# A change to a kernel

A Trainium2 kernel in raw Bass. Each change is traced through the code before it is run; then its result is given, and at the end why.

## The inputs

From the reference program:

~~~python
D_MODEL = 1024
BATCH = 1
SEQ = 128
DEPTH = 2
DEC_BATCH = 1
DEC_SEQ = 256
PAST_LEN = 128
GRID_W = 64
D_CONV = D_MODEL // 4
D_HYENA = D_MODEL // 4
D_ATTN = D_MODEL - D_CONV - D_HYENA
DIFF_DK = 64
N_HEADS = D_ATTN // (2 * DIFF_DK)
DIFF_DV = 2 * DIFF_DK
IN_COLS = 2 * D_CONV + 3 * D_HYENA + 3 * D_ATTN
CONV_WIDTH = 31
SHORT_WIDTH = 3
HYENA_ORDER = 2
HYENA_EMB = 17
HYENA_BANDS = (HYENA_EMB - 1) // 2
HYENA_HIDDEN = 64
HYENA_MIN_DECAY = math.log(1e-2) / 1.5
HYENA_MAX_DECAY = math.log(1e-2) / 0.3
N_EXPERTS = 64
TOP_K = 8
N_GROUPS = 8
TOPK_GROUPS = 4
GROUP_SCORE_TOP = 2
D_EXPERT = 256
D_SHARED = 256
ROUTED_SCALE = 2.5
EXPERT_BLOCK = 128
Q_BLOCK = 128
ROPE_BASE = 10000.0
EPS = 1e-6
N_MOD = 6
kernel_name = 'diff_hymba_flow_step'
~~~

The reference program's inputs, by name, type and shape:

~~~text
x_prompt: float32 [1, 128, 1024]
x_sample: float32 [1, 256, 1024]
cache_k: float32 [1, 2, 4, 128, 128]
cache_v: float32 [1, 2, 4, 128, 128]
c: float32 [1, 1024]
c_ctx: float32 [1024]
w_mod: float32 [2, 1024, 6144]
b_mod: float32 [2, 6144]
g_pre_mix: float32 [2, 1024]
g_post_mix: float32 [2, 1024]
g_pre_ffn: float32 [2, 1024]
g_post_ffn: float32 [2, 1024]
w_in: float32 [2, 1024, 2816]
w_out: float32 [2, 1024, 1024]
conv_w: float32 [2, 31, 256]
conv_b: float32 [2, 256]
conv_ln_g: float32 [2, 256]
conv_ln_b: float32 [2, 256]
hy_short_w: float32 [2, 3, 768]
hy_short_b: float32 [2, 768]
hy_w1: float32 [2, 17, 64]
hy_b1: float32 [2, 64]
hy_w2: float32 [2, 64, 64]
hy_b2: float32 [2, 64]
hy_freq: float32 [2, 64]
hy_w3: float32 [2, 64, 1024]
hy_bias: float32 [2, 2, 256]
lam_q1: float32 [2, 64]
lam_k1: float32 [2, 64]
lam_q2: float32 [2, 64]
lam_k2: float32 [2, 64]
subln_g: float32 [2, 128]
router_w: float32 [2, 1024, 64]
router_b: float32 [2, 64]
exp_w_gate: float32 [2, 64, 1024, 256]
exp_w_up: float32 [2, 64, 1024, 256]
exp_w_down: float32 [2, 64, 256, 1024]
sh_w_gate: float32 [2, 1024, 256]
sh_w_up: float32 [2, 1024, 256]
sh_w_down: float32 [2, 256, 1024]
~~~

## The kernel

This version passes the check below. Parts that the changes do not touch are left out, as marked.

~~~python
import math
from contextlib import ExitStack
import concourse.bass as bass
from concourse import mybir
F32 = mybir.dt.float32
F32R = mybir.dt.float32r
ALU = mybir.AluOpType
ACT = mybir.ActivationFunctionType
AX = mybir.AxisListType.X
P = 128
DM = 1024
KD = DM // P
DEPTH = 2
NT = 3
TOK = NT * P
# ... lines 16 to 22 left out
CAW = CBW - CW + 1
NE = 64
DE = 256
EPS = 1e-6
NMOD = 12
NCH = NMOD + 3 + 3 + 2
SLOTS = 3
CHW = 4096
EXW = 3 * KD * DE
NPC = 6
# ... lines 33 to 57 left out
    def sig(self, ins, sem):
        ins.then_inc(sem, 1)
        self.n[id(sem)] = self.n.get(id(sem), 0) + 1
    def wait(self, sem, back=0):
# ... lines 62 to 66 left out
def build(nc, I, O):
    lam_init = [0.8 - 0.6 * math.exp(-0.3 * l) for l in range(DEPTH)]
    with ExitStack() as ctx:
        def sb(name, shape, dt=F32, c=ctx):
            return c.enter_context(nc.sbuf_tensor(name, shape, dt))
        X = sb("X", [P, NT, DM])
        with ExitStack() as ht:
# ... lines 74 to 81 stand in the diff
        PR = sb("PR", [P, NPAR])
        COND = sb("COND", [P, KD, 2])
        MODC = sb("MODC", [P, 6, KD, 2])
        ASC = sb("ASC", [P, 2, KD, 2])
        GC = sb("GC", [P, 2, KD, 2])
        ST = sb("ST", [P, 64])
        HALF = sb("HALF", [P, 4])
# ... lines 89 to 94 stand in the diff
            RW = sb("RW", [P, 6, RWW], c=mx)
            CO = sb("CO", [P, 6, TOK], c=mx)
            CB = sb("CB", [P, 2, CBW], c=mx)
            CA = sb("CA", [P, 2, CAW], c=mx)
            SG = sb("SG", [P, 2, TOK], c=mx)
            KS = sb("KS", [P, NT, 2, 2, 256], c=mx)
            QT = sb("QT", [P, NH, TOK], c=mx)
            KT = sb("KT", [P, NH, 512], c=mx)
            VC = sb("VC", [P, NH, P], c=mx)
# ... lines 104 to 111 stand in the diff
            WDL = sb("WDL", [P, 2, 2, 512], F32R, c=me)
            EH = sb("EH", [P, 2, KD, P], F32R, c=me)
            EL = sb("EL", [P, 2, KD, P], F32R, c=me)
            AH = sb("AH", [P, 2, P], F32R, c=me)
            AL = sb("AL", [P, 2, P], F32R, c=me)
            SEL_ = sb("SELT", [P, NT, P], F32R, c=me)
            RHE = sb("RHE", [P, NT, 4], F32R, c=me)
            RH = sb("RH", [P, NT, NE, 2], F32R, c=me)
# ... lines 120 to 126 left out
        GSC = RSM[:, 0:24].rearrange("p (t g) -> p t g", t=NT)
        CM1 = RSM[:, 24:88].rearrange("p (i j) -> p i j", i=8)
        CM2 = RSM[:, 88:152].rearrange("p (i j) -> p i j", i=8)
# ... lines 130 to 135 stand in the diff
        PS = [ctx.enter_context(nc.psum_tensor(f"PS{i}", [P, 512], F32)) for i in range(8)]
        def cst(name, rows=P):
            a, b = CONST[name]
            return CST[0:rows, a:b]
        def par(name, rows=P):
            a, b = PAR[name]
            return PR[0:rows, a:b]
        ident = cst("ident")
        CN = CB[:, :, :].rearrange("p a b -> p (a b)")[:, 0:2 * TOK].rearrange("p (c n) -> p c n", c=2)
# ... lines 145 to 151 left out
        FEATS, W1 = PR[64:81, w3a:w3a + TOK], PR[64:81, w3a + TOK:w3a + TOK + 64]
# ... lines 153 to 166 left out
        def piece(q, b):
            if q < 4:
                ks = slice(2 * q, 2 * q + 2)
                return (rawgu[b][:, ks], WGH[:, ks, :].rearrange("p k (w f) -> p k w f", w=2),
                        WGL[:, ks, :].rearrange("p k (w f) -> p k w f", w=2))
            return rawdn[b][:, q - 4], WDH[:, q - 4], WDL[:, q - 4]
        sems = {}
        def sem(name):
            if name not in sems:
                sems[name] = ctx.enter_context(nc.semaphore(name))
            return sems[name]
        const_in, par_in, ctx_in, kv_out, y_out = map(
            sem, ("const_in", "par_in", "ctx_in", "kv_out", "y_out"))
        chunk_in = [sem(f"chunk_in{i}") for i in range(SLOTS)]
        class Mix:
            def __init__(self, l):
# ... lines 183 to 188 stand in the diff
                self.sh_gu = sem(f"sh_gu_{l}")
                self.sh_at = sem(f"sh_at_{l}")
                self.sh_dn = sem(f"sh_dn_{l}")
                self.sh_sig = sem(f"sh_sig_{l}")
                self.sh_a1 = sem(f"sh_a1_{l}")
# ... lines 194 to 217 stand in the diff
             "pe_hid", "pe_filt", "pe_spec", "mod_used", "pe_grow", "pe_hT", "pe_u", "pe_ztr", "pe_zspec",
             "pe_conv", "pe_ln", "pe_qk", "pe_S", "pe_PT", "pe_O", "pe_OT", "pe_y", "pe_rt", "pe_tk",
             "pe_pos"))
        (a_hid, a_spec, a_cond, a_lam, a_grow, a_ss, a_hT, a_u, a_zt, a_ln, a_qk, a_exp, a_PT, a_oss, a_OT,
         a_yss, a_rt, a_tk) = map(sem, (
             "a_hid", "a_spec", "a_cond", "a_lam", "a_grow", "a_ss", "a_hT", "a_u", "a_zt", "a_ln", "a_qk",
             "a_exp", "a_PT", "a_oss", "a_OT", "a_yss", "a_rt", "a_tk"))
        (d_cond, d_fr, d_arg, d_filt, d_mod, d_ms, d_xn, d_hT, d_u, d_cv, d_sc, d_rope, d_ln, d_zs, d_gate,
         d_max, d_P, d_oms, d_on, d_yms, d_x, d_rt, d_tk, d_pos, d_res, d_lam) = map(sem, (
             "d_cond", "d_fr", "d_arg", "d_filt", "d_mod", "d_ms", "d_xn", "d_hT", "d_u", "d_cv", "d_sc",
             "d_rope", "d_ln", "d_zs", "d_gate", "d_max", "d_P", "d_oms", "d_on", "d_yms", "d_x", "d_rt", "d_tk",
             "d_pos", "d_res", "d_lam"))
        p_half, p_pad, p_pow = map(sem, ("p_half", "p_pad", "p_pow"))
        K_FILT, K_MOD, K_AU, K_DU, K_CV, K_SC, K_ROPE, K_LN, K_ZS, K_GATE, K_P, K_RT, K_POS = (
# ... lines 232 to 244 left out
        def _(sp):
            def chunk(l, i):
# ... lines 247 to 249 left out
                elif j < NMOD:
                    sp.wait_ge(mod_used, NMOD * l + j + 1)
                elif j < NMOD + 3:
                    sp.wait_ge(pe_u, 19 * l + min(4 * (j - NMOD + 1), 10))
                else:
                    sp.wait_ge(pe_u, 19 * l + 10 + 3 * (j - NMOD - 2))
                if i < NMOD:
                    src = I["wmod"][l, i]
                elif i < NMOD + 3:
                    src = I["wfm"][l, :, (i - NMOD) * CHW:min((i - NMOD + 1) * CHW, 10 * DM)]
                elif i < NMOD + 6:
                    src = I["wtm"][l, i - NMOD - 3]
                else:
                    src = I["wo"][l, i - NMOD - 6]
                s = i % SLOTS
                sp.dma_start(RING[:, s * CHW:s * CHW + src.shape[-1]], src).then_inc(chunk_in[s], 16)
            def expert(m, b, gate, up, down):
                sp.dma_start(raw[b][:, 0:2048], gate).then_inc(m.raw_in[b], 16)
                sp.dma_start(raw[b][:, 2048:4096], up).then_inc(m.raw_in[b], 16)
# ... lines 269 to 276 stand in the diff
            sp.dma_start(X[:, :, :], I["x"]).then_inc(const_in, 16)
            for l in range(DEPTH):
                for i in range(SLOTS):
                    chunk(l, i)
                if l > 0:
                    sp.wait_ge(d_x, 6 * l)
                sp.dma_start(KT[:, :, P:2 * P], I["ck"][l]).then_inc(ctx_in, 16)
                sp.dma_start(VC[:, :, :], I["cv"][l]).then_inc(ctx_in, 16)
                for i in range(SLOTS, NCH):
                    chunk(l, i)
                for c, out in ((1, "ok"), (2, "ov")):
                    sp.wait_ge(a_u, K_AU * l + au(10 + 3 * c))
                    sp.dma_start(O[out][0, l].rearrange("h s d -> s h d"),
                                 QKV[:, 0, 512 * c:512 * c + 512].rearrange("p (h d) -> p h d", h=NH)).then_inc(kv_out, 16)
                sp.wait_ge(pe_y, 6 * (l + 1))
                m = mixes[l]
                expert(m, 0, I["sh_w_gate"][l].rearrange("(p k) n -> p (k n)", p=P),
                       I["sh_w_up"][l].rearrange("(p k) n -> p (k n)", p=P),
# ... lines 295 to 320 stand in the diff
            own.do(nc.gpsimd.memset(HALF[:, :], -0.5), p_half)
# ... lines 322 to 327 stand in the diff
                own.sig(nc.gpsimd.memset(CB[:, :, :], 0.0), p_pad)
                own.sig(nc.gpsimd.memset(RW[:, :, :], 0.0), p_pad)
                power(d_ms, 2 * l + 1, 3, 3)
                for u in range(NUN):
# ... lines 332 to 337 stand in the diff
            def mod_chunk(l, i):
                s = i % SLOTS
# ... lines 340 to 344 left out
                for k in range(KD):
                    for c in range(4):
                        col = (sec * KD + k) * 2
                        mm = nc.tensor.matmul(PS[0][:, col:col + 2], w[:, c, k, :], COND[:, 4 * hf + c, :],
                                              start=(i == 0 and k == 0 and c == 0), stop=(i == NMOD - 1),
                                              skip_group_check=True)
                mm.then_inc(mod_used, 1)
            def spectra(l, q):
# ... lines 353 to 356 left out
                for part, f in ((0, FA), (1, FB)):
                    if q == 0:
                        w = cst("cf1" if part == 0 else "sf1")
# ... lines 360 to 375 left out
            def to_features(l, r):
                pe.wait_ge(d_xn, 6 * l + 3 * r + 3)
                for k in range(KD):
# ... lines 379 to 383 left out
                    for t in range(NT):
                        dst = PS[4 + k % 2][:, 0:P] if t == 0 else PS[k % 4][:, t * P:(t + 1) * P]
                        mm = nc.tensor.transpose(dst, XNK[:, t, k, :], ident)
# ... lines 387 to 395 left out
            def gate_up(m, q, b):
                for k in (2 * q, 2 * q + 1):
                    nc.tensor.matmul(PS[6][:, :], EH[:, b, k, :], WGH[:, k, :], start=(k == 0), stop=False)
                    nc.tensor.matmul(PS[6][:, :], EH[:, b, k, :], WGL[:, k, :], start=False, stop=False)
                    mm = nc.tensor.matmul(PS[6][:, :], EL[:, b, k, :], WGH[:, k, :], start=False, stop=(k == KD - 1))
                return mm
            def down(hf, dst):
                for j in range(2):
                    nc.tensor.matmul(dst, AH[:, j, :], WDH[:, hf, j, :], start=(j == 0), stop=False)
# ... lines 405 to 410 stand in the diff
                    pe.wait_ge(m.sh_el, t + 1)
                    if t == 0:
                        pe.wait_ge(a_rt, l + 1)
                    for q in range(4):
                        pe.wait_ge(m.w_split, q + 1)
                        mm = gate_up(m, q, t % 2)
                    mm.then_inc(m.sh_gu, 1)
                    if t == 0:
                        pe.wait_ge(d_rt, K_RT * (l + 1))
                        for a in range(NT + 1):
                            n = min(a + 1, NT)
                            for c in range(n):
                                w = cst("before") if c == a else cst("mean")
                                mm = nc.tensor.matmul(PS[7][:, a * NE:(a + 1) * NE], w, SELM[:, c, :],
                                                      start=(c == 0), stop=(c == n - 1))
                        mm.then_inc(pe_pos, 1)
                        pe.wait_ge(d_pos, K_POS * (l + 1))
                    pe.wait_ge(m.sh_act, t + 1)
                    for j in range(2):
                        mm = nc.tensor.transpose(PS[7][:, j * P:(j + 1) * P], ACTV.rearrange("p (q j) -> p j q", j=2)[:, j, :], ident)
# ... lines 431 to 521 stand in the diff
                        a_round(NE * r)
            for l in range(DEPTH):
                pe.wait_ge(const_in, 32)
                pe.wait_ge(par_in, 16 * (l + 1))
                if l > 0:
                    pe.wait_ge(d_x, 6 * l)
                nc.tensor.matmul(PS[7][0:64, 0:TOK], W1, FEATS, start=True, stop=True).then_inc(pe_hid, 1)
                mod_chunk(l, 0)
                pe.wait_ge(a_hid, 2 * l + 1)
                nc.tensor.matmul(PS[7][0:64, 0:TOK], par("w2", 64), HID[:, 3, :], start=True, stop=True).then_inc(pe_hid, 1)
                mod_chunk(l, 1)
                pe.wait_ge(a_hid, 2 * l + 2)
                for t in range(NT):
# ... lines 535 to 537 left out
                    for half in range(2):
                        mm = nc.tensor.matmul(PS[b + half][:, :], HID[:, 4, t * P:(t + 1) * P],
                                              par("w3", 64)[:, half * 512:(half + 1) * 512], start=True, stop=True)
# ... lines 541 to 594 left out
                for o in range(2):
# ... lines 596 to 605 left out
                    for q in range(NT):
                        for part in range(2):
                            dst = PS[q][:, part * 256:(part + 1) * 256]
# ... lines 609 to 632 left out
                for i in range(NUN + 2):
# ... lines 634 to 664 left out
                    if i >= 2:
# ... lines 666 to 669 left out
                        nc.tensor.transpose(PS[6][:, 0:P], ON[:, u % 2, :], ident).then_inc(pe_OT, 1)
# ... lines 671 to 693 left out
                for t in range(NT):
                    for hf in range(2):
# ... lines 696 to 698 left out
                        mm.then_inc(pe_tk, 1)
                mixture_pe(l)
        @block.scalar
        def _(act):
            own = Own(act)
            sc = nc.scalar
# ... lines 705 to 717 left out
            def features(l, r):
                for k in range(KD):
                    act.wait_ge(pe_hT, 8 * (2 * l + r) + k + 1)
                    own.sig(sc.activation(HT[:, k, 0:P], PS[4 + k % 2][:, 0:P], ACT.Identity,
                                          bias=MODC[:, 3 * r, k, 0:1], scale=ASC[:, r, k, 0:1]), a_hT)
            def y_squares(l, r, ready):
                for t in range(NT):
                    for hf in range(2):
                        ready(t, hf)
                        own.sig(sc.activation(SCR[:, 0:512], PS[2 * t + hf][:, :], ACT.Square,
                                              accum_out=ST[:, 6 + 2 * t + hf:7 + 2 * t + hf]), a_yss)
                        own.wait(a_yss)
            def mixture_act(l):
                m = mixes[l]
                def raws(b, n):
                    act.wait_ge(m.raw_in[b], n)
                def rnd(q, b):
                    src, high, _ = piece(q, b)
                    sc.activation(high, src, ACT.Copy).then_inc(m.w_round, 1)
                def tokens(t):
                    if t == 2:
                        act.wait_ge(m.sh_gu, 1)
                    sc.activation(EH[:, t % 2, :, :], HT[:, :, t * P:(t + 1) * P], ACT.Copy).then_inc(m.sh_eh, 1)
                own.wait(a_hT)
                tokens(0)
                raws(0, 48)
# ... lines 744 to 752 stand in the diff
                for t in range(NT):
                    act.wait_ge(m.sh_gu, t + 1)
                    if t == 0:
                        act.wait_ge(d_pos, K_POS * (l + 1))
                    else:
                        act.wait_ge(m.sh_a1, t)
                    sc.activation(SGM, PS[6][:, 0:DE], ACT.Sigmoid).then_inc(m.sh_sig, 1)
                    if t == 0:
                        tokens(2)
                    act.wait_ge(m.sh_at, t + 1)
                    if t > 0:
# ... lines 764 to 787 stand in the diff
                        if hf == 0 and prev:
                            act.wait_ge(m.sc_done, E)
                        sc.activation(YH[:, hf * 512:(hf + 1) * 512], PS[6 + hf][:, :], ACT.Copy).then_inc(m.a_y, 1)
                        if nxt:
                            rnd(4 + hf, b)
                def a_round(E0, half):
# ... lines 794 to 801 stand in the diff
                        step(2 * i + E0, 0, 48 * i + (48 * half + 96))
                        step(2 * i + (E0 + 1), 1, 48 * i + (48 * half + 96))
                    step(E0 + (NE - 2), 0, 48 * half + (48 * (NE // 2 - 1) + 96))
                    step(E0 + (NE - 1), 1, None, nxt=False)
                    act.wait_ge(m.sc_done, E0 + NE)
                act.wait_ge(m.sh_dn, NT)
                a_round(0, 0)
                with act.If(rounds > 1):
                    with act.Fori(1, rounds) as r:
                        a_round(NE * r, NE // 2 * r)
            act.wait_ge(const_in, 32)
            own.sig(sc.activation(COND[:, :, :].rearrange("p k c -> p (k c)"), cst("cond"), ACT.Sigmoid), a_cond)
            for l in range(DEPTH):
                act.wait_ge(par_in, 16 * (l + 1))
                squares(l, 0)
                for n in range(2):
                    act.wait_ge(d_arg, 8 * l + 4 * (n + 1))
                    own.sig(sc.activation(HID[:, 3 + n, :], HID[:, 2, :], ACT.Sin, scale=2 * math.pi), a_hid)
                act.wait_ge(d_fr, 5 * (l + 1))
                own.sig(sc.activation(ST[:, 34:36], ST[:, 32:34], ACT.Exp), a_lam)
# ... lines 822 to 890 left out
                def y_ready(t, hf):
# ... lines 892 to 904 left out
        def _(dve):
# ... lines 906 to 919 left out
            def residual(l, r):
# ... lines 921 to 926 left out
                for t in range(NT):
                    c = 0 if t == 0 else 1
                    for hf in range(2):
                        cols = slice(hf * 512, (hf + 1) * 512)
# ... lines 931 to 962 left out
            def slots(l):
                for c in range(NT):
# ... lines 965 to 967 left out
                    do(v.tensor_copy(RHE[:, c, 2:3], cst("tokid")[:, c:c + 1]), d_pos)
                    do(v.tensor_scalar(RHE[:, c, 3:4], cst("tokid")[:, c:c + 1], 0.0, None, ALU.mult), d_pos)
                dve.wait_ge(pe_pos, l + 1)
                before = PS[7][:, 0:NT * NE].rearrange("p (t e) -> p t e", t=NT)
                do(v.scalar_tensor_tensor(out=POS, in0=before, scalar=256.0, in1=SELM, op0=ALU.mult, op1=ALU.mult), d_pos)
                do(v.tensor_tensor(POS, POS, SELM, ALU.add), d_pos)
                do(v.tensor_scalar(POS, POS, -1.0, None, ALU.add), d_pos)
                do(v.tensor_reduce(RSM[:, 190:191], PS[7][:, NT * NE:(NT + 1) * NE], AX, ALU.max), d_pos)
                do(v.tensor_scalar(RSM[:, 191:192], RSM[:, 190:191], P / 256.0, 1.0, ALU.is_gt, ALU.add), d_pos)
                do(v.tensor_scalar(RSM[:, 192:193], RSM[:, 190:191], 2 * P / 256.0, RSM[:, 191:192], ALU.is_gt, ALU.add), d_pos)
                do(v.tensor_copy(NRD[:, :], RSM[:, 192:193]), d_pos)
            def mixture_dve(l):
                m = mixes[l]
                def split(n, q, b):
                    dve.wait_ge(m.w_round, n)
                    src, high, low = piece(q, b)
                    v.tensor_tensor(low, src, high.bitcast(F32), ALU.subtract).then_inc(m.w_split, 1)
                def tokens(t):
                    dve.wait_ge(m.sh_eh, t + 1)
                    v.tensor_tensor(EL[:, t % 2, :, :], HT[:, :, t * P:(t + 1) * P], EH[:, t % 2, :, :].bitcast(F32),
                                    ALU.subtract).then_inc(m.sh_el, 1)
                dve.wait_ge(kv_out, 32 * (l + 1))
# ... lines 990 to 1001 stand in the diff
                slots(l)
                for t in range(NT):
# ... lines 1004 to 1008 left out
                        tokens(2)
                    dve.wait_ge(m.sh_ah, t + 1)
# ... lines 1011 to 1076 stand in the diff
                               cst("cond"), ALU.mult), d_cond)
            for l in range(DEPTH):
                dve.wait_ge(par_in, 16 * (l + 1))
# ... lines 1080 to 1084 left out
                do(v.tensor_reduce(ST[:, 32:34], FW[:, 0:P].rearrange("p (a b) -> p a b", a=2), AX, ALU.add), d_fr)
                for n in range(2):
# ... lines 1087 to 1089 left out
                    do(v.tensor_scalar(HID[:, 0, :], PS[7][0:64, 0:TOK], FRS[:, 0:1], FRS[:, 1 + n:2 + n], ALU.mult, ALU.add), d_arg)
                    do(v.tensor_scalar(HID[:, 1, :], HID[:, 0, :], MAGIC, -MAGIC, ALU.add, ALU.add), d_arg)
                    do(v.tensor_tensor(HID[:, 2, :], HID[:, 0, :], HID[:, 1, :], ALU.subtract), d_arg)
                    do(v.tensor_scalar(HID[:, 2, :], HID[:, 2, :], 0.4999999, -0.4999999, ALU.min, ALU.max), d_arg)
                dve.wait_ge(a_lam, l + 1)
                do(v.tensor_scalar(ST[:, 36:37], ST[:, 34:35], ST[:, 35:36], lam_init[l], ALU.subtract, ALU.add), d_lam)
                win = cst("win").rearrange("p (t n) -> p t n", t=NT)
                win0 = cst("win0").rearrange("p (t n) -> p t n", t=NT)
# ... lines 1098 to 1125 left out
                for w in range(CW):
                    for c in range(2):
                        src = CB[:, c, w:w + CAW]
# ... lines 1129 to 1140 left out
                for w in range(3):
                    for c in range(6):
                        for first, n, off in ((0, P, 0), (P, 256, P + 1)):
                            src = RW[:, c, off + w:off + w + n]
                            dst = CO[:, c, first:first + n]
# ... lines 1146 to 1148 left out
                                sig(v.tensor_scalar(dst, src, sw[:, c, 0:1], par("sb")[:, c:c + 1], ALU.mult, ALU.add), d_sc)
# ... lines 1150 to 1189 left out
                def z_gate(o):
                    for c in range(2):
# ... lines 1192 to 1195 left out
                        dst = z if o == 0 else YT[:, 2 + c, :]
# ... lines 1197 to 1249 left out
def _constants():
    import numpy as np
    c = {"ident": np.eye(P), "mean": np.full((P, P), 1.0 / 256), "tri": np.tile((np.arange(8)[None] < np.arange(8)[:, None]).reshape(1, 64), (P, 1))}
# ... lines 1253 to 1273 left out
    c["iota"] = np.tile(np.arange(TOK), (P, 1))
# ... lines 1275 to 1277 left out
    pos = np.arange(256)
# ... lines 1279 to 1344 left out
~~~

## The check

Each version is built for the chip and then run in the instruction-level simulator with its race detector on. The run must end, and the outputs must be finite and agree with the reference within bounds. A version can fail by a data race, a semaphore race, a deadlock, NaN or inf, wrong values, a read of memory that it has not written, or a refusal by the build. The simulator fills memory that was never written with NaN and refuses most reads of bytes that still belong to an earlier tile. The race detector takes semaphore waits and drains, with what follows from them, as order. Queue order serves between TensorE's matmuls and transposes, except in the row-tile case below; on another engine it does not order a compute instruction's write after an earlier compute instruction's read, whatever the distance. It also counts as data races, when nothing orders them, two engines on one PSUM bank and 32-partition quadrant, reads included; two matmuls from different row tiles of one tiling mode into one bank and quadrant; and two Pool instructions in which different Q7 cores both read or both write the same 16 partitions, the cores being counted from each operand's start partition. A wait on an engine's compute instruction covers its earlier compute instructions. Most reads of SBUF or PSUM bytes last written under another tensor's name are refused, padding included.

## Change 1, to the kernel above

~~~diff
--- before.py
+++ after.py
@@ -74,8 +74,8 @@
             HT = sb("HT", [P, KD, TOK], c=ht)
         YH = sb("YH", [P, DM], F32R)
         YL = sb("YL", [P, DM], F32R)
-        SCAT = sb("SCAT", [P, TOK], F32R)
-        sb("FILL", [P, KD * TOK - 2 * DM - TOK])
+        SCAT = sb("SCAT", [P, 2, TOK], F32R)
+        sb("unused", [P, KD * TOK - 2 * DM - 2 * TOK])
         RING = sb("RING", [P, SLOTS * CHW])
         GROW = sb("GROW", [P, 2, DM])
         CST = sb("CST", [P, NCONST])
@@ -89,6 +89,8 @@
         SCR = sb("SCR", [P, 1088])
         RSM = sb("RSM", [P, 200])
         NRD = sb("NRD", [P, 1], mybir.dt.int32)
+        IDX = sb("IDX", [P, 2], mybir.dt.int32)
+        h_rows = nc.dram_tensor("h_rows", [TOK, DM], F32, kind="Internal").ap()
         with ExitStack() as mx:
             QKV = sb("QKV", [P, NT, 3 * 512], c=mx)
             YT = sb("YT", [P, 8, TOK], c=mx)
@@ -104,8 +106,8 @@
             YS = sb("YS", [P, NT, 2, 256], c=mx)
             ON = sb("ON", [P, 2, P], c=mx)
         with ExitStack() as me:
-            TH = sb("TH", [P, NT, KD, P], F32R, c=me)
-            TL = sb("TL", [P, NT, KD, P], F32R, c=me)
+            HTOK = sb("HTOK", [P, NT, DM], c=me)
+            XG = sb("XG", [P, 2, DM], c=me)
             WGH = sb("WGH", [P, KD, 512], F32R, c=me)
             WGL = sb("WGL", [P, KD, 512], F32R, c=me)
             WDH = sb("WDH", [P, 2, 2, 512], F32R, c=me)
@@ -130,6 +132,7 @@
         RNK, PEN, TOP = RSM[:, 152:160], RSM[:, 160:168], RSM[:, 168:176]
         SUM = RSM[:, 176:178]
         LST = RSM[:, 180:188].rearrange("p (b c) -> p b c", b=2)
+        PCOL = RSM[:, 194:197]
         POS = RS3
         ACTV = SCR[:, 192:448]
         SGM = SCR[:, 448:704]
@@ -183,6 +186,7 @@
                 self.raw_in = [sem(f"raw_in{b}_{l}") for b in range(2)]
                 self.w_round = sem(f"w_round_{l}")
                 self.w_split = sem(f"w_split_{l}")
+                self.w_split4 = sem(f"w_split4_{l}")
                 self.pe_piece = sem(f"pe_piece_{l}")
                 self.sh_eh = sem(f"sh_eh_{l}")
                 self.sh_el = sem(f"sh_el_{l}")
@@ -194,24 +198,28 @@
                 self.sh_act = sem(f"sh_act_{l}")
                 self.sh_ah = sem(f"sh_ah_{l}")
                 self.sh_al = sem(f"sh_al_{l}")
-                self.d_sel = sem(f"d_sel_{l}")
-                self.pe_fill = sem(f"pe_fill_{l}")
-                self.ev_fill = sem(f"ev_fill_{l}")
+                self.h_out = sem(f"h_out_{l}")
+                self.p_shift = sem(f"p_shift_{l}")
+                self.p_rhe = sem(f"p_rhe_{l}")
+                self.p_sel = sem(f"p_sel_{l}")
+                self.p_scat = sem(f"p_scat_{l}")
+                self.rows_in = sem(f"rows_in_{l}")
                 self.pe_list = sem(f"pe_list_{l}")
-                self.pe_at = sem(f"pe_at_{l}")
+                self.d_lcp = sem(f"d_lcp_{l}")
+                self.d_lw = sem(f"d_lw_{l}")
+                self.d_list = sem(f"d_list_{l}")
+                self.pe_rows = sem(f"pe_rows_{l}")
+                self.a_eh = sem(f"a_eh_{l}")
+                self.d_el = sem(f"d_el_{l}")
                 self.a_sig = sem(f"a_sig_{l}")
                 self.d_a1 = sem(f"d_a1_{l}")
                 self.d_act = sem(f"d_act_{l}")
+                self.pe_at = sem(f"pe_at_{l}")
                 self.a_h = sem(f"a_h_{l}")
                 self.d_al = sem(f"d_al_{l}")
-                self.d_list = sem(f"d_list_{l}")
-                self.d_scat = sem(f"d_scat_{l}")
                 self.a_y = sem(f"a_y_{l}")
                 self.y_ready = sem(f"y_ready_{l}")
                 self.sc_done = sem(f"sc_done_{l}")
-                self.d_shift = sem(f"d_shift_{l}")
-                self.d_rhe = sem(f"d_rhe_{l}")
-                self.d_lcp = sem(f"d_lcp_{l}")
         mixes = [Mix(l) for l in range(DEPTH)]
         (pe_hid, pe_filt, pe_spec, mod_used, pe_grow, pe_hT, pe_u, pe_ztr, pe_zspec, pe_conv, pe_ln, pe_qk,
          pe_S, pe_PT, pe_O, pe_OT, pe_y, pe_rt, pe_tk, pe_pos) = map(sem, (
@@ -269,8 +277,9 @@
                 sp.dma_start(raw[b][:, 4096:6144], down).then_inc(m.raw_in[b], 16)
             def row(w, l, e):
                 return w[l, bass.ds(e, 1)].rearrange("a (p k) n -> p (a k n)", p=P)
-            def routed(m, l, e, b, seen):
-                sp.wait_ge(m.w_split, seen)
+            def routed(m, l, e, b, before):
+                sp.wait_ge(m.w_split, (NPC - 1) * before)
+                sp.wait_ge(m.w_split4, before)
                 expert(m, b, row(I["exp_w_gate"], l, e), row(I["exp_w_up"], l, e), row(I["exp_w_down"], l, e))
             sp.dma_start(CST[:, :], I["consts"]).then_inc(const_in, 16)
             sp.dma_start(PR[:, :], I["par"][0]).then_inc(par_in, 16)
@@ -295,26 +304,33 @@
                        I["sh_w_down"][l].rearrange("(p k) n -> p (k n)", p=P))
                 sp.wait_ge(m.w_split, 1)
                 expert(m, 1, row(I["exp_w_gate"], l, 0), row(I["exp_w_up"], l, 0), row(I["exp_w_down"], l, 0))
+                for t in range(NT):
+                    sp.wait_ge(a_tk, 3 * l + t + 1)
+                    sp.wait_ge(d_tk, 3 * l + t + 1)
+                    sp.dma_start(h_rows[t * P:(t + 1) * P], HTOK[:, t, :]).then_inc(m.h_out, 16)
+                routed(m, l, 1, 0, 1)
                 sp.wait_ge(d_pos, K_POS * (l + 1))
                 if l + 1 < DEPTH:
                     sp.dma_start(PR[:, :], I["par"][l + 1]).then_inc(par_in, 16)
-                routed(m, l, 1, 0, NPC)
                 rounds = sp.value_load(NRD[0:1, 0:1], min_val=1, max_val=NT)
                 with sp.Fori(0, NE // 2 - 1) as i:
-                    routed(m, l, 2 * i + 2, 1, 12 * i + 2 * NPC)
-                    routed(m, l, 2 * i + 3, 0, 12 * i + 3 * NPC)
+                    routed(m, l, 2 * i + 2, 1, 2 * i + 2)
+                    routed(m, l, 2 * i + 3, 0, 2 * i + 3)
                 with sp.If(rounds > 1):
                     with sp.Fori(1, rounds) as r:
                         with sp.Fori(0, NE // 2) as i:
-                            routed(m, l, 2 * i, 1, r * (NE * NPC) + 12 * i)
-                            routed(m, l, 2 * i + 1, 0, r * (NE * NPC) + (12 * i + NPC))
-                sp.wait_ge(m.w_split, rounds * (NE * NPC) + NPC)
+                            routed(m, l, 2 * i, 1, r * NE + 2 * i)
+                            routed(m, l, 2 * i + 1, 0, r * NE + (2 * i + 1))
+                sp.wait_ge(m.w_split, rounds * (NE * (NPC - 1)) + (NPC - 1))
+                sp.wait_ge(m.w_split4, rounds * NE + 1)
             for t in range(NT):
                 sp.wait_ge(d_x, 6 * (DEPTH - 1) + 4 + t)
                 dst = O["op"][0] if t == 0 else O["os"][0, (t - 1) * P:t * P]
                 sp.dma_start(dst, X[:, t, :]).then_inc(y_out, 16)
             sp.wait_ge(y_out, 16 * NT)
             sp.wait_ge(kv_out, 32 * DEPTH)
+            for m in mixes:
+                sp.wait_ge(m.h_out, 16 * NT)
         @block.gpsimd
         def _(pool):
             own = Own(pool)
@@ -322,6 +338,69 @@
             def power(src_ready, n, a, w):
                 pool.wait_ge(src_ready, n)
                 own.sig(nc.gpsimd.tensor_tensor(ST[:, a + w:a + 2 * w], ST[:, a:a + w], HALF[:, 0:w], ALU.pow), p_pow)
+            def mixture_pool(l):
+                m = mixes[l]
+                def after(sem, n):
+                    pool.wait_ge(sem, n)
+                    pool.wait_ge(d_pos, K_POS * (l + 1))
+                def split(E, b):
+                    after(m.w_round, NPC * E + (NPC + 5))
+                    src, high, low = piece(4, b)
+                    nc.gpsimd.tensor_tensor(low, src, high.bitcast(F32), ALU.subtract).then_inc(m.w_split4, 1)
+                def select(E, e, free=True):
+                    if free:
+                        after(m.pe_list, E)
+                    weight = RH[:, :, bass.ds(e, 1), :].bitcast(F32).rearrange("p t a c -> p (t a) c")
+                    nc.gpsimd.tensor_copy(RHE[:, :, 0:2], weight)
+                    nc.gpsimd.tensor_copy(PCOL, POS[:, :, bass.ds(e, 1)].rearrange("p t a -> p (t a)")).then_inc(m.p_rhe, 1)
+                    after(m.p_rhe, E + 1)
+                    for t in range(NT):
+                        nc.gpsimd.tensor_scalar(SEL_[:, t, :], cst("iota")[:, 0:P], PCOL[:, t:t + 1], None,
+                                                ALU.is_equal).then_inc(m.p_sel, 1)
+                def gather(E, b, free=True):
+                    after(m.d_list, E + 1)
+                    if free:
+                        after(m.pe_rows, 2 * E - 2)
+                    pool.indirect_dma_start(XG[:, b, :], None, h_rows,
+                                            bass.IndirectOffsetOnAxis(ap=IDX[:, b:b + 1], axis=0)).then_inc(m.rows_in, 16)
+                def step(E, e, b, prev=True, nxt=True, nxt2=True):
+                    if nxt2:
+                        select(E + 2, e + 2)
+                    if prev:
+                        after(m.sc_done, E - 1)
+                    after(m.d_list, E + 1)
+                    nc.gpsimd.tensor_scalar(SCAT[:, b, :], cst("iota"), LST[:, b, 3:4], None, ALU.is_equal).then_inc(m.p_scat, 1)
+                    if nxt2:
+                        gather(E + 2, b)
+                    if nxt:
+                        split(E + 1, b)
+                def a_round(E0, first):
+                    if first:
+                        split(E0 - 1, 0)
+                    select(E0, 0, free=not first)
+                    if first:
+                        pool.wait_ge(m.h_out, 16 * NT)
+                    gather(E0, 0, free=not first)
+                    select(E0 + 1, 1)
+                    gather(E0 + 1, 1, free=not first)
+                    split(E0, 1)
+                    step(E0, 0, 0, prev=False)
+                    step(E0 + 1, 1, 1, prev=False)
+                    with pool.Fori(1, NE // 2 - 1) as i:
+                        step(2 * i + E0, 2 * i, 0)
+                        step(2 * i + (E0 + 1), 2 * i + 1, 1)
+                    step(E0 + (NE - 2), NE - 2, 0, nxt2=False)
+                    step(E0 + (NE - 1), NE - 1, 1, nxt=False, nxt2=False)
+                    after(m.sc_done, E0 + NE)
+                pool.wait_ge(d_pos, K_POS * (l + 1))
+                rounds = pool.value_load(NRD[0:1, 0:1], min_val=1, max_val=NT)
+                a_round(0, True)
+                with pool.If(rounds > 1):
+                    with pool.Fori(1, rounds) as r:
+                        nc.gpsimd.tensor_scalar(POS, POS, -float(P), None, ALU.add).then_inc(m.p_shift, 1)
+                        pool.wait_ge(m.p_shift, r)
+                        pool.wait_ge(d_pos, K_POS * (l + 1))
+                        a_round(NE * r, False)
             for l in range(DEPTH):
                 if l > 0:
                     pool.wait_ge(d_x, 6 * l)
@@ -332,6 +411,7 @@
                     power(d_oms, NUN * l + u + 1, 24 + 2 * (u % 2), 1)
                 power(d_yms, 4 * l + 2, 12, 3)
                 power(d_ms, 2 * l + 2, 3, 3)
+                mixture_pool(l)
                 power(d_yms, 4 * l + 4, 12, 3)
         @block.tensor
         def _(pe):
@@ -405,6 +485,11 @@
                     nc.tensor.matmul(dst, AH[:, j, :], WDL[:, hf, j, :], start=False, stop=False)
                     mm = nc.tensor.matmul(dst, AL[:, j, :], WDH[:, hf, j, :], start=False, stop=(j == 1))
                 return mm
+            def split_down(m, E, hf):
+                if hf == 0:
+                    pe.wait_ge(m.w_split4, E + 2)
+                else:
+                    pe.wait_ge(m.w_split, (NPC - 1) * E + 2 * (NPC - 1))
             def mixture_pe(l):
                 m = mixes[l]
                 for t in range(NT):
@@ -431,91 +516,87 @@
                     mm.then_inc(m.sh_at, 1)
                     pe.wait_ge(m.sh_al, t + 1)
                     if t == 0:
-                        pe.wait_ge(a_tk, 6 * (l + 1))
-                        pe.wait_ge(d_tk, 6 * (l + 1))
+                        pe.wait_ge(a_tk, 3 * (l + 1))
+                        pe.wait_ge(d_tk, 3 * (l + 1))
                     for hf in range(2):
-                        pe.wait_ge(m.w_split, 5 + hf)
+                        split_down(m, -1, hf)
                         mm = down(hf, PS[2 * t + hf][:, :])
                     mm.then_inc(m.sh_dn, 1)
                 rounds = pe.value_load(NRD[0:1, 0:1], min_val=1, max_val=NT)
-                def fill(E, g, b, free):
-                    if g == 0:
-                        pe.wait_ge(m.d_sel, E + 1)
-                        free()
+                def rows(E, h, b):
+                    if h == 0:
+                        pe.wait_ge(m.rows_in, 16 * E + 16)
                     else:
-                        pe.wait_ge(m.ev_fill, 4 * E + g)
-                    src = TH if g % 2 == 0 else TL
+                        pe.wait_ge(m.a_eh, 2 * E + 1)
+                        pe.wait_ge(m.d_el, 2 * E + 1)
                     for c in range(4):
-                        k = 4 * (g // 2) + c
-                        for t in range(NT):
-                            mm = nc.tensor.matmul(PS[7][:, c * P:(c + 1) * P], src[:, t, k, :], SEL_[:, t, :],
-                                                  start=(t == 0), stop=(t == NT - 1))
-                    mm.then_inc(m.pe_fill, 1)
+                        k = 4 * h + c
+                        mm = nc.tensor.transpose(PS[7][:, c * P:(c + 1) * P], XG[:, b, k * P:(k + 1) * P], ident)
+                    mm.then_inc(m.pe_rows, 1)
                 def lists(E):
+                    pe.wait_ge(m.p_sel, NT * E + NT)
                     for t in range(NT):
                         mm = nc.tensor.matmul(PS[7][:, 256:260], SEL_[:, t, :], RHE[:, t, :], start=(t == 0), stop=(t == NT - 1))
                     mm.then_inc(m.pe_list, 1)
-                def scatter(E, tiles):
+                def scatter(E, b, tiles):
                     if 0 in tiles:
                         pe.wait_ge(m.y_ready, 2 * E + 2)
-                        pe.wait_ge(m.d_scat, E + 1)
+                        pe.wait_ge(m.p_scat, E + 1)
                     for t in tiles:
                         for hf in range(2):
                             cols = slice(hf * 512, (hf + 1) * 512)
-                            nc.tensor.matmul(PS[2 * t + hf][:, :], SCAT[:, t * P:(t + 1) * P], YH[:, cols], start=False, stop=False,
-                                             skip_group_check=True)
-                            mm = nc.tensor.matmul(PS[2 * t + hf][:, :], SCAT[:, t * P:(t + 1) * P], YL[:, cols], start=False, stop=True,
-                                                  skip_group_check=True)
+                            w = SCAT[:, b, t * P:(t + 1) * P]
+                            nc.tensor.matmul(PS[2 * t + hf][:, :], w, YH[:, cols], start=False, stop=False, skip_group_check=True)
+                            mm = nc.tensor.matmul(PS[2 * t + hf][:, :], w, YL[:, cols], start=False, stop=True, skip_group_check=True)
                     if NT - 1 in tiles:
                         mm.then_inc(m.sc_done, 1)
-                def step(E, b, prev=True, nxt=True):
-                    def free():
-                        if prev:
-                            pe.wait_ge(m.y_ready, 2 * E)
-                        else:
-                            pe.wait_ge(m.d_list, E + 1)
+                def step(E, b, prev=True, nxt=True, nxt2=True):
                     if prev:
                         pe.wait_ge(m.y_ready, 2 * E - 1)
                     for q in range(4):
-                        pe.wait_ge(m.w_split, NPC * E + (NPC + 1 + q))
-                        pe.wait_ge(m.ev_fill, 4 * E + (2 if q < 2 else 4))
+                        pe.wait_ge(m.w_split, (NPC - 1) * E + (NPC + q))
+                        if q in (0, 2):
+                            pe.wait_ge(m.a_eh, 2 * E + (q // 2 + 1))
+                            pe.wait_ge(m.d_el, 2 * E + (q // 2 + 1))
                         gate_up(m, q, b).then_inc(m.pe_piece, 1)
-                        if nxt:
-                            fill(E + 1, q, 1 - b, free)
+                        if q == 1 and prev:
+                            pe.wait_ge(m.y_ready, 2 * E)
+                        if q in (1, 2) and nxt:
+                            rows(E + 1, q - 1, 1 - b)
                     if prev:
-                        scatter(E - 1, (0, 1))
+                        scatter(E - 1, 1 - b, (0, 1))
                     pe.wait_ge(m.d_act, E + 1)
                     if nxt:
-                        pe.wait_ge(m.ev_fill, 4 * E + 8)
-                    elif prev:
-                        pe.wait_ge(m.y_ready, 2 * E)
+                        pe.wait_ge(m.a_eh, 2 * E + 4)
+                        pe.wait_ge(m.d_el, 2 * E + 4)
+                    if nxt2:
+                        lists(E + 2)
                     for j in range(2):
                         mm = nc.tensor.transpose(PS[7][:, j * P:(j + 1) * P], ACTV.rearrange("p (q j) -> p j q", j=2)[:, j, :], ident)
                     mm.then_inc(m.pe_at, 1)
-                    if nxt:
-                        lists(E + 1)
                     if prev:
-                        scatter(E - 1, (2,))
+                        scatter(E - 1, 1 - b, (2,))
                     pe.wait_ge(m.d_al, E + 1)
                     for hf in range(2):
-                        pe.wait_ge(m.w_split, NPC * E + (NPC + 5 + hf))
-                        if hf == 1 and nxt:
-                            pe.wait_ge(m.d_list, E + 2)
+                        split_down(m, E, hf)
+                        if hf == 1 and nxt2:
+                            pe.wait_ge(m.d_list, E + 3)
                         down(hf, PS[6 + hf][:, :]).then_inc(m.pe_piece, 1)
                 def a_round(E0):
-                    fill(E0, 0, 0, lambda: None)
-                    for g in range(1, 4):
-                        fill(E0, g, 0, None)
-                    pe.wait_ge(m.ev_fill, 4 * E0 + 4)
                     lists(E0)
+                    pe.wait_ge(m.d_list, E0 + 1)
+                    lists(E0 + 1)
+                    pe.wait_ge(m.d_list, E0 + 2)
+                    rows(E0, 0, 0)
+                    rows(E0, 1, 0)
                     step(E0, 0, prev=False)
                     step(E0 + 1, 1)
                     with pe.Fori(1, NE // 2 - 1) as i:
                         step(2 * i + E0, 0)
                         step(2 * i + (E0 + 1), 1)
-                    step(E0 + (NE - 2), 0)
-                    step(E0 + (NE - 1), 1, nxt=False)
-                    scatter(E0 + (NE - 1), (0, 1, 2))
+                    step(E0 + (NE - 2), 0, nxt2=False)
+                    step(E0 + (NE - 1), 1, nxt=False, nxt2=False)
+                    scatter(E0 + (NE - 1), 1, (0, 1, 2))
                 a_round(0)
                 with pe.If(rounds > 1):
                     with pe.Fori(1, rounds) as r:
@@ -744,9 +825,9 @@
                 rnd(0, 0)
                 rnd(1, 0)
                 for n in range(6):
-                    act.wait_ge(pe_tk, 6 * l + n + 1)
-                    own.sig(sc.activation(TH[:, n // 2, 4 * (n % 2):4 * (n % 2) + 4, :].rearrange("p k q -> p (k q)"),
-                                          PS[n][:, :], ACT.Copy), a_tk)
+                    if n % 2 == 0:
+                        act.wait_ge(pe_tk, 6 * l + n + 1)
+                        own.sig(sc.activation(HTOK[:, n // 2, 0:512], PS[n][:, :], ACT.Copy), a_tk)
                     if n < 4:
                         rnd(2 + n, 0)
                 tokens(1)
@@ -764,24 +845,23 @@
                         act.wait_ge(m.sh_dn, t)
                     sc.activation(AH[:, :, :].rearrange("p j s -> p (j s)"), PS[7][:, 0:DE], ACT.Copy).then_inc(m.sh_ah, 1)
                 rounds = act.value_load(NRD[0:1, 0:1], min_val=1, max_val=NT)
-                def ev(E, g, b):
-                    act.wait_ge(m.pe_fill, 4 * E + (g + 1))
-                    dst = (EH if g % 2 == 0 else EL)[:, b, 4 * (g // 2):4 * (g // 2) + 4, :]
-                    sc.activation(dst.rearrange("p k s -> p (k s)"), PS[7][:, :], ACT.Copy).then_inc(m.ev_fill, 1)
+                def rows(E, h, b):
+                    act.wait_ge(m.pe_rows, 2 * E + (h + 1))
+                    sc.activation(EH[:, b, 4 * h:4 * h + 4, :].rearrange("p k s -> p (k s)"), PS[7][:, :],
+                                  ACT.Copy).then_inc(m.a_eh, 1)
                 def step(E, b, raw_n, prev=True, nxt=True):
                     for q in range(4):
+                        if nxt and q == 0:
+                            raws(b, raw_n)
+                        if q == 3 or nxt:
+                            act.wait_ge(m.pe_piece, NPC * E + (q + 1))
                         if q == 3:
-                            act.wait_ge(m.pe_piece, NPC * E + 4)
                             sc.activation(SGM, PS[6][:, 0:DE], ACT.Sigmoid).then_inc(m.a_sig, 1)
                         if nxt:
-                            ev(E + 1, q, 1 - b)
-                            if q == 0:
-                                raws(b, raw_n)
-                            act.wait_ge(m.pe_piece, NPC * E + (q + 1))
+                            if q in (2, 3):
+                                rows(E + 1, q - 2, 1 - b)
                             rnd(q, b)
                     act.wait_ge(m.pe_at, E + 1)
-                    if nxt:
-                        act.wait_ge(m.pe_list, E + 2)
                     sc.activation(AH[:, :, :].rearrange("p j s -> p (j s)"), PS[7][:, 0:DE], ACT.Copy).then_inc(m.a_h, 1)
                     for hf in range(2):
                         act.wait_ge(m.pe_piece, NPC * E + (5 + hf))
@@ -794,8 +874,8 @@
                     raws(1, 48 * half + 48)
                     for q in range(NPC):
                         rnd(q, 1)
-                    for g in range(4):
-                        ev(E0, g, 0)
+                    for h in range(2):
+                        rows(E0, h, 0)
                     step(E0, 0, 48 * half + 96, prev=False)
                     step(E0 + 1, 1, 48 * half + 96)
                     with act.Fori(1, NE // 2 - 1) as i:
@@ -990,12 +1070,10 @@
                 tokens(0)
                 split(1, 0, 0)
                 split(2, 1, 0)
-                for n in range(6):
-                    dve.wait_ge(a_tk, 6 * l + n + 1)
-                    dst = [x[:, n // 2, 4 * (n % 2):4 * (n % 2) + 4, :].rearrange("p k q -> p (k q)") for x in (TL, TH)]
-                    sig(v.tensor_tensor(dst[0], PS[n][:, :], dst[1].bitcast(F32), ALU.subtract), d_tk)
-                    if n < 4:
-                        split(3 + n, 2 + n, 0)
+                for t in range(NT):
+                    dve.wait_ge(pe_tk, 6 * l + 2 * t + 2)
+                    sig(v.tensor_copy(HTOK[:, t, 512:1024], PS[2 * t + 1][:, :]), d_tk)
+                    split(3 + t + t // 2, 2 + t + t // 2, 0)
                 tokens(1)
                 dve.wait_ge(a_rt, l + 1)
                 route()
@@ -1011,66 +1089,61 @@
                     v.tensor_tensor(AL[:, :, :].rearrange("p j s -> p (j s)"), PS[7][:, 0:DE],
                                     AH[:, :, :].rearrange("p j s -> p (j s)").bitcast(F32), ALU.subtract).then_inc(m.sh_al, 1)
                 rounds = dve.value_load(NRD[0:1, 0:1], min_val=1, max_val=NT)
-                def select(E, e, free):
-                    if free:
-                        dve.wait_ge(m.pe_list, E)
-                    pos = POS[:, :, bass.ds(e, 1)].to_broadcast([P, NT, P])
-                    slot = cst("iota")[:, 0:P].unsqueeze(1).to_broadcast([P, NT, P])
-                    v.tensor_copy(RHE[:, :, 0:2], RH[:, :, bass.ds(e, 1), :].bitcast(F32).rearrange("p t a c -> p (t a) c")).then_inc(m.d_rhe, 1)
-                    dve.wait_ge(m.d_rhe, E + 1)
-                    v.tensor_tensor(SEL_[:, :, :], slot, pos, ALU.is_equal).then_inc(m.d_sel, 1)
-                def lst(E, b):
+                def rows(E, h, b):
+                    dve.wait_ge(m.a_eh, 2 * E + (h + 1))
+                    high, low = [x[:, b, 4 * h:4 * h + 4, :].rearrange("p k s -> p (k s)") for x in (EH, EL)]
+                    v.tensor_tensor(low, PS[7][:, :], high.bitcast(F32), ALU.subtract).then_inc(m.d_el, 1)
+                def lst(E, b, old=True):
                     dve.wait_ge(m.pe_list, E + 1)
+                    if old:
+                        dve.wait_ge(m.p_scat, E - 1)
                     v.tensor_copy(LST[:, b, 1:4], PS[7][:, 256:259]).then_inc(m.d_lcp, 1)
                     dve.wait_ge(m.d_lcp, E + 1)
-                    v.tensor_tensor(LST[:, b, 0:1], LST[:, b, 1:2], LST[:, b, 2:3], ALU.add).then_inc(m.d_list, 1)
-                def step(E, e, b, prev=True, nxt=True, nxt2=True):
+                    v.tensor_tensor(LST[:, b, 0:1], LST[:, b, 1:2], LST[:, b, 2:3], ALU.add).then_inc(m.d_lw, 1)
+                    v.tensor_copy(IDX[:, b:b + 1], LST[:, b, 3:4]).then_inc(m.d_list, 1)
+                def step(E, b, nxt=True, nxt2=True):
                     for q in range(4):
                         if q == 3:
                             dve.wait_ge(m.a_sig, E + 1)
-                            dve.wait_ge(m.d_list, E + 1)
+                            dve.wait_ge(m.d_lw, E + 1)
                             v.scalar_tensor_tensor(out=ACTV, in0=PS[6][:, 0:DE], scalar=LST[:, b, 0:1], in1=SGM,
                                                    op0=ALU.mult, op1=ALU.mult).then_inc(m.d_a1, 1)
                             dve.wait_ge(m.d_a1, E + 1)
                             v.tensor_tensor(ACTV, PS[6][:, DE:2 * DE], ACTV, ALU.mult).then_inc(m.d_act, 1)
                         if nxt:
+                            if q in (2, 3):
+                                rows(E + 1, q - 2, 1 - b)
                             split(NPC * E + (2 * NPC + q + 1), q, b)
                     dve.wait_ge(m.a_h, E + 1)
                     v.tensor_tensor(AL[:, :, :].rearrange("p j s -> p (j s)"), PS[7][:, 0:DE],
                                     AH[:, :, :].rearrange("p j s -> p (j s)").bitcast(F32), ALU.subtract).then_inc(m.d_al, 1)
-                    if nxt:
-                        lst(E + 1, 1 - b)
                     if nxt2:
-                        select(E + 2, e + 2, True)
-                    if prev:
-                        dve.wait_ge(m.sc_done, E)
-                    v.tensor_scalar(SCAT[:, :], cst("iota"), LST[:, b, 3:4], None, ALU.is_equal).then_inc(m.d_scat, 1)
+                        lst(E + 2, b)
                     for hf in range(2):
                         dve.wait_ge(m.a_y, 2 * E + (hf + 1))
                         v.tensor_tensor(YL[:, hf * 512:(hf + 1) * 512], PS[6 + hf][:, :],
                                         YH[:, hf * 512:(hf + 1) * 512].bitcast(F32), ALU.subtract).then_inc(m.y_ready, 1)
-                        if nxt:
-                            split(NPC * E + (2 * NPC + 5 + hf), 4 + hf, b)
-                def a_round(E0):
-                    select(E0, 0, False)
-                    for q in range(NPC):
+                    if nxt:
+                        split(NPC * E + (2 * NPC + 6), 5, b)
+                def a_round(E0, first):
+                    for e in range(2):
+                        lst(E0 + e, e, old=not first)
+                    for q in (0, 1, 2, 3, 5):
                         split(NPC * E0 + (NPC + q + 1), q, 1)
-                    lst(E0, 0)
-                    select(E0 + 1, 1, True)
-                    step(E0, 0, 0, prev=False)
-                    step(E0 + 1, 1, 1)
+                    for h in range(2):
+                        rows(E0, h, 0)
+                    step(E0, 0)
+                    step(E0 + 1, 1)
                     with dve.Fori(1, NE // 2 - 1) as i:
-                        step(2 * i + E0, 2 * i, 0)
-                        step(2 * i + (E0 + 1), 2 * i + 1, 1)
-                    step(E0 + (NE - 2), NE - 2, 0, nxt2=False)
-                    step(E0 + (NE - 1), NE - 1, 1, nxt=False, nxt2=False)
+                        step(2 * i + E0, 0)
+                        step(2 * i + (E0 + 1), 1)
+                    step(E0 + (NE - 2), 0, nxt2=False)
+                    step(E0 + (NE - 1), 1, nxt=False, nxt2=False)
                     dve.wait_ge(m.sc_done, E0 + NE)
-                a_round(0)
+                a_round(0, True)
                 with dve.If(rounds > 1):
                     with dve.Fori(1, rounds) as r:
-                        v.tensor_scalar(POS, POS, -float(P), None, ALU.add).then_inc(m.d_shift, 1)
-                        dve.wait_ge(m.d_shift, r)
-                        a_round(NE * r)
+                        a_round(NE * r, False)
             dve.wait_ge(const_in, 32)
             dve.wait_ge(a_cond, 1)
             do(v.tensor_tensor(COND[:, :, :].rearrange("p k c -> p (k c)"), COND[:, :, :].rearrange("p k c -> p (k c)"),
~~~

### Trace

1. Hunks in order.
- SCAT becomes `[P, 2, TOK]` and the filler shrinks. IDX, DRAM `h_rows` and PCOL are added.
- HTOK (3072 floats) and XG (2048) replace TH and TL (6144).
- Semaphores `w_split4`, `h_out`, `p_*`, `rows_in`, `d_lw`, `a_eh`, `d_el` are added.
- SP stores HTOK rows and gates `routed` on two split counts.
- Pool gains `mixture_pool`: split of piece 4, selection, gather, SCAT.
- PE replaces `fill` by transposes of XG into PS[7] and issues lists two experts ahead.
- ACT and DVE evacuate PS[2t] and PS[2t+1] to HTOK, then PS[7] to EH and EL. DVE keeps `lst`, now with IDX.

2. Space. 2048 + 768 + 256 = 3072 = KD*TOK, so the HT overlay closes. The `me` stack loses 1024 floats. IDX adds 8 bytes per partition. Nothing here passes a limit.

3. Token rows. ACT writes `HTOK[:, n // 2, 0:512]` at n = 0, 2, 4, and `a_tk` ends at 3 per layer. DVE writes the other half from PS[2t+1] after `pe_tk` 2t+2, and `d_tk` ends at 3. The engines use different banks. The `me` tensors lie over the `mx` ones. ACT's writes fall on bytes that it wrote before behind the same `pe_tk` counts. DVE's writes follow its `kv_out` wait. SP waits on both counts before each store. Pool waits `h_out` 48, all three stores, before the first gather.

4. Split counts. DVE handles pieces 0, 1, 2, 3 and 5. For the shared expert, t = 0, 1, 2 gives `split(3, 2)`, `split(4, 3)`, `split(6, 5)`. `split_down` at E = -1 needs `w_split4` 1 and `w_split` 5. Pool's `split(-1, 0)` waits `w_round` 5, which is piece 4. Does Pool's `d_pos` wait close a cycle with PE? PE emits `pe_pos` at t = 0 before it needs `w_split4`, so it does not. SP's final counts are 5*64*rounds + 5 and 64*rounds + 1, which match.

5. Selection and SCAT. `select(E)` waits `pe_list` E, so lists(E-1) has read SEL_ and RHE. The RHE and PCOL copies are followed by a wait on `p_rhe`. SCAT[b] at E waits `sc_done` E-1, which covers scatter(E-2). LST[b] is rewritten for E+2 after `p_scat` E+1. All Pool operands are in SBUF and start at partition 0, so one core meets one group of 16 partitions. These close.

6. Steady-state gather. In step E Pool issues `gather(E + 2, b)` after `d_list` E+3. That follows PE's lists(E+2), which follows `pe.wait_ge(m.a_eh, 2 * E + 4)`. That count needs both halves of rows(E+1), which need `rows_in` 16E+32. So gathers E and E+1 have landed before gather E+2 starts. At E = 20: `d_list` 23 follows `a_eh` 44, which follows `rows_in` 352 = 16*22. IDX[b] and XG[b] are free too. At E0+62 and E0+63 there are no further gathers.

7. Is the same true in the preamble? With E0 = 0:
- Pool issues `gather(E0, 0, free=not first)` after `d_list` 1, with +16 on `rows_in`.
- It runs `select(1, 1)`, which waits `pe_list` 1, `p_rhe` 2 and `d_pos`.
- It issues `gather(1, 1)` after `d_list` 2, again with +16 on `rows_in`.

What stands behind `d_list` 2? PE's lists(1), which waits `p_sel` 6 and comes after `pe.wait_ge(m.d_list, E0 + 1)`. DVE's `lst` waits only `pe_list` and its own counts. Nothing there waits on `rows_in`, so gather 1 may be issued while gather 0 is moving data.

8. The consumer is `rows(E0, 0, 0)`, with `pe.wait_ge(m.rows_in, 16 * E + 16)`, here 16. Before it PE waits only for `d_list` 2, the event that also releases gather 1. Two DMAs are in flight on one semaphore, and the wait wants half of their total of 32. By the Trainium skill's "DMA: Bandwidth & Descriptors", the SDMA engines finish independently, and two DMAs in flight on one semaphore can fill the count before the first has landed. Issue on one Pool queue is no substitute. The wait of 16 can therefore be met by gather 1's increments while XG[:, 0] is unfinished. This is a semaphore race on the printed lines.

9. Do the other multi-DMA semaphores escape this? `raw_in[b]` takes three loads and is waited at 48, and the next load on that buffer waits for the splits. `h_out` on Pool is waited at its total of 48. Only `rows_in` has a wait at a partial total with both transfers outstanding. It recurs in later rounds: at E0 = 64 the wait is 1040 with gathers 64 and 65 both possibly open.

10. PS[7] in the first step. `rows(E0, 1, 0)` fills PS[7] after `a_eh` 1 and `d_el` 1. Step 0 with q = 0 waits only those values again. At q = 1, `if q == 1 and prev` is skipped, and `rows(1, 0, 1)` waits only `rows_in` 32 before writing PS[7]. ACT reads the previous contents for `a_eh` 2 and DVE for `d_el` 2, and PE waits for these only at q = 2. Could `w_split` 7 cover DVE's read? DVE runs its five splits before `rows(E0, h, 0)`, so it does not. This is a data race on PS[7]. It is met after the first `rows_in` wait. In steady steps the previous step's wait on `a_eh` 2E+2 closes this place.

11. Lists and PS[7] inside a step. lists(E+2) writes columns 256:260, then the transposes write 0:256. ACT reads after `pe_at`, DVE after `a_h`, and DVE's list read precedes `d_list` E+3, which PE waits for before down half 1. This order holds.

12. Weighing. Two faults stand, both independent of layer. The partial-total wait on `rows_in` in the preamble comes first in PE's program. The unguarded overwrite of PS[7] in the first step comes after it. No build refusal is visible, and counts and values otherwise agree. The forecast is a semaphore race at the first `rows_in` wait. The PS[7] data race is the alternative if the detector takes the two gathers' increments as ordered.

Verdict before the run: it fails with a semaphore race (chance of passing: 4 in 100).

### Result

The version failed with a semaphore race.

~~~text
SemaphoreRace: Pool (I-490) increments semaphore 129:rows_in_0 from 16 to 32 and is not ordered after PE (I-2686)'s wait for it >= 16, which can be met by Pool (I-476) (incremented it to 16) and also by this update: on hardware the wait may pass after either.
~~~

## Trying a fix

Steps 7 and 8 found this: Pool I-476 is `gather(E0, 0)`, raising rows_in_0 to 16; I-490 is `gather(E0 + 1, 1)`, to 32; PE I-2686 waits for 16 in `rows(E0, 0, 0)`. Step 10's PS[7] overwrite is mended too.

~~~diff
--- before.py
+++ after.py
@@ -383,4 +383,5 @@
                     gather(E0, 0, free=not first)
                     select(E0 + 1, 1)
+                    after(m.rows_in, 16 * E0 + 16)
                     gather(E0 + 1, 1, free=not first)
                     split(E0, 1)
@@ -590,4 +591,6 @@
                     rows(E0, 0, 0)
                     rows(E0, 1, 0)
+                    pe.wait_ge(m.a_eh, 2 * E0 + 2)
+                    pe.wait_ge(m.d_el, 2 * E0 + 2)
                     step(E0, 0, prev=False)
                     step(E0 + 1, 1)
~~~

Pool now issues the second gather only after the first has landed, so its increment follows those that PE's wait counts, in every round. PE lets both PS[7] readers finish the second half before step E0 refills the bank, as steady steps do. Neither wait closes a cycle: the first gather needs nothing later, and ACT and DVE run `rows(E0, 1, 0)` before their first step. No semaphore is added. A hidden fault in lines left out remains the risk. Chance of passing: 82 in 100.

The patched version passed the check.

The run confirms that the patched version passes; it was not run on a chip. The race is cured with more order than needed: Pool waits for the first gather, so the preamble gathers no longer overlap and Pool's work behind them waits too. PE's two waits stand before step E0's first `gate_up`, though its pieces q = 0 and 1 do not need them. `rows(E0 + 1, 0, 1)` is the first that does, and q = 2 waits for the same counts itself. No run tested that hunk alone, so the PS[7] mend is not proven.

## Why change 1 failed

An increment that a wait does not count is safe when it is ordered after the wait, or after the increments that the wait counted. The Trainium skill's DMA page asks for one semaphore per in-flight slot. Before the change no gather existed: PE built the rows from SBUF in `fill`, ordered by `ev_fill`. A chip would be harmed: PE could transpose `XG[:, 0]` before its gather has landed.

The trace in hindsight. The forecast was right about the failure. Steps 7 and 8 decided it. Step 6's count, 352 at E = 20, recomputes and explains why the steady loop is ordered. The result settles the `rows_in` doubt of layer 0; the repeat at 1040 in a later round was not reported. Nor was the PS[7] overwrite of step 10, since the message names only the first failure. By the code it is real: `w_split` 7 can be reached before DVE's `rows`. The patched version does not have it, because PE waits for `a_eh` 2 and `d_el` 2 before the first step.

To carry over. When a change double-buffers gathers on one counting semaphore, check the preamble apart from the loop: if the second gather is ordered neither after the wait for the first nor after the first has landed, its increments can help to meet that wait. Each buffer can have its own semaphore, or the wait can ask for the total of both gathers, or the second gather can be issued after the first has landed, which gives up their overlap.
